# Two transformer blocks with mixed attention, feed-forwards and memory cross-attention

A Trainium2 kernel in raw Bass, and a series of changes to it. Each change is traced through the code, then its result is given.

`build_chunks` lists the large weight matrices as a sequence of chunks, and `build_plan` turns them into one ordered list of steps for the engines `pe`, `act`, `dve` and `pool`. Each chunk is split into a high and a low part by `hi` and `lo` in a ring of three slots, two chunks ahead, and `mm` multiplies it in two parts, with `hook` placing attention and recurrence steps of the queued chains between and after them. `run` emits each engine's steps in plan order, and every step adds one to its engine's semaphore, so `at(...)` names a step by its count. Steps other than `hi` and `lo` on `act`, `dve` and `pool` first wait for all earlier steps of their own engine. Across engines the steps wait on those counts, and `plan.take` records which reader must release a PSUM bank before it is written again.

## The inputs

The reference program's inputs, by name, type and shape:

~~~text
x: float32 [1, 256, 1024]
mem: float32 [1, 256, 1024]
norm_mix: float32 [1, 1024]
w_in: float32 [1, 1024, 8204]
fox_fbias: float32 [1, 4]
fox_qnorm: float32 [1, 128]
fox_knorm: float32 [1, 128]
gdn_conv: float32 [1, 4, 1536]
gdn_a_log: float32 [1, 4]
gdn_dt_bias: float32 [1, 4]
gdn_onorm: float32 [1, 128]
gate_bias: float32 [1, 3072]
w_oa: float32 [1, 512, 1024]
w_ob: float32 [1, 512, 1024]
w_oc: float32 [1, 512, 1024]
w_out: float32 [1, 1024, 1024]
norm_xq: float32 [1, 1024]
norm_mem: float32 [1, 1024]
w_mq: float32 [1, 1024, 512]
w_mkv: float32 [1, 1024, 1024]
mq_norm: float32 [1, 128]
mk_norm: float32 [1, 128]
w_mo: float32 [1, 512, 1024]
norm_ffn: float32 [1, 1024]
w_up: float32 [1, 1024, 5632]
ffn_conv: float32 [1, 3, 5632]
ffn_conv_b: float32 [1, 5632]
w_down: float32 [1, 2816, 1024]
mem_2: float32 [1, 256, 1024]
ffn1_pre_g_2: float32 [1, 1024]
ffn1_w_gate_2: float32 [1, 1024, 2816]
ffn1_w_up_2: float32 [1, 1024, 2816]
ffn1_w_down_2: float32 [1, 2816, 1024]
ffn1_post_g_2: float32 [1, 1024]
mix_pre_g_2: float32 [1, 1024]
w_in_2: float32 [1, 1024, 2048]
pool_w_2: float32 [1, 4, 128, 128]
pool_scale_2: float32 [1, 512]
w_out_2: float32 [1, 1024, 1024]
mix_post_g_2: float32 [1, 1024]
xa_pre_g_2: float32 [1, 1024]
mem_g_2: float32 [1, 1024]
xa_wq_2: float32 [1, 1024, 1024]
xa_wkv_2: float32 [1, 1024, 2048]
xa_wo_2: float32 [1, 1024, 1024]
xa_post_g_2: float32 [1, 1024]
ffn2_pre_g_2: float32 [1, 1024]
ffn2_w_gate_2: float32 [1, 1024, 2816]
ffn2_w_up_2: float32 [1, 1024, 2816]
ffn2_w_down_2: float32 [1, 2816, 1024]
ffn2_post_g_2: float32 [1, 1024]
~~~

## The kernel

This version passes the check below. Parts that the changes do not touch are left out, as marked.

~~~python
from contextlib import ExitStack
import numpy as np
import concourse.bass as bass
from concourse import mybir
F32 = mybir.dt.float32
F32R = mybir.dt.float32r
ALU = mybir.AluOpType
ACT = mybir.ActivationFunctionType
AX_X = mybir.AxisListType.X
P = 128
T = 256
NT = T // P
D = 1024
KD = D // P
HD = 128
NH = 4
DFF = 2816
KF = DFF // P
EPS = 1e-6
NEG = -1e30
CH = 64
RING = 3
LEAD = 2
FQ, FK, FV, FF = 0, 512, 1024, 1536
GQ = 1540
GB = GQ + 3 * 512
GA = GB + 4
GZ = GA + 4
SQ = GZ + 512
SK, SV = SQ + 512, SQ + 1024
GATES = SQ + 3 * 512
# ... lines 32 to 45 left out
class Plan:
    def __init__(self):
        self.steps, self.number, self.engine = [], {}, {}
        self.count = {"pe": 0, "act": 0, "dve": 0, "pool": 0}
        self.chunks, self.bank_read, self.bank_wait, self.ready, self.fresh = [], {}, {}, {}, {}
    def add(self, engine, name, *args):
        self.count[engine] += 1
        self.steps.append((engine, name, args))
        self.number[(name, *args)] = self.count[engine]
        self.engine[name] = engine
    def take(self, user, banks, reader):
        self.bank_wait[user] = [r for r in dict.fromkeys(self.bank_read.get(b) for b in banks) if r]
        for b in banks:
            self.bank_read[b] = reader
def build_chunks(w):
    out = []
    def kpn(a):
        return a.rearrange("(k p) n -> p k n", p=P)
    def cols(name, c0, x, banks, evac, **k):
        out.append(dict(kind="A", srcs=[((0, 256), kpn(w[name][:, c0:c0 + 256]))], x=x, banks=banks, evac=evac, **k))
    def vals(name, c0, x, evac, **k):
        for half in range(2):
            out.append(dict(kind="V", half=half, srcs=[((0, 512), kpn(w[name][512 * half:512 * half + 512, c0:c0 + 512]))],
                            x=x, banks=(2, 3), evac=evac if half else None, **k))
    def rows(name, n, x, evac):
        for j in range(n):
            out.append(dict(kind="R", j=j, last=j == n - 1, srcs=[((0, 1024), kpn(w[name][256 * j:256 * j + 256, :]))],
                            x=x, banks=(4, 5, 6, 7), evac=evac if j == n - 1 else None, name=name))
# ... lines 74 to 94 left out
    for i in range(12):
        cols(win, GATES + 256 * i, "x", (turn % 2,), "gate", i=i)
        turn += 1
    for br, name in ((2, "w_oc"), (0, "w_oa"), (1, "w_ob")):
        for i in range(2):
            out.append(dict(kind="O", srcs=[((0, 512), kpn(w[name][:, 512 * i:512 * i + 512]))], x="y%d" % br, br=br,
                            i=i, banks=(2 * i, 2 * i + 1), evac="gated"))
    rows("w_out", 4, "x", "resid")
    for i in range(2):
        cols("w_mkv", 256 * i, "m1", (i,), "copy", to="mk", i=i)
    for i in range(2):
        cols("w_mq", 256 * i, "x", (i,), "copy", to="mq", i=i)
    vals("w_mkv", 512, "m1", "vcopy", to="mv")
    def xa_k(i):
        cols("xa_wkv_2", 256 * i, "m2", (i % 2,), "copy", to="xk", i=i)
    def xa_v(i):
        vals("xa_wkv_2", 1024 + 512 * i, "m2", "vcopy", to="xv%d" % i)
    xa_k(0)
    xa_k(1)
    rows("w_mo", 2, "ym", "resid")
    xa_k(2)
    def ffn(f, gate, up, down, c_up):
        for i in range(KF // 2):
            b = 2 * ((KF // 2 - 1 - i) % 4)
            cols(gate, 256 * i, "x", (b,), None, f=f, i=i, part="gate")
            cols(up, c_up + 256 * i, "x", (b + 1,), "ffn", f=f, i=i, part="up")
        rows(down, KF // 2, "h%d" % f, "resid" if f == 0 else "post")
    ffn(0, "w_up", "w_up", "w_down", DFF)
    xa_k(3)
    ffn(1, "ffn1_w_gate_2", "ffn1_w_up_2", "ffn1_w_down_2", 0)
    xa_v(0)
    win = "w_in_2"
    for i in range(4):
        cols(win, 256 * i, "x", (i % 2,), "copy", to="qk", i=i)
    vals(win, 1024, "x", "vcopy", to="bv")
    for i in range(2):
        cols(win, 1536 + 256 * i, "x", (i % 2,), "copy", to="pin", i=i)
    rows("w_out_2", 4, "y5", "post")
    xa_v(1)
    for i in range(4):
        cols("xa_wq_2", 256 * i, "x", (i % 2,), "copy", to="xq", i=i)
    rows("xa_wo_2", 4, "y5", "post")
    ffn(2, "ffn2_w_gate_2", "ffn2_w_up_2", "ffn2_w_down_2", 0)
    for c in out:
        c.setdefault("name", "")
    return out
def build_plan(chunks):
    pl = Plan()
    pl.chunks = chunks
    n = len(chunks)
    side = []
    ready = {f"y{br}": [("yl", br)] for br in range(3)}
    ready["ym"] = [("ol", "mem", 2), ("ol", "mem", 3)]
    def hook(k=1):
        for chain in list(side):
            for _ in range(k):
                if chain:
                    for s in chain.pop(0):
                        place(s)
        side[:] = [chain for chain in side if chain]
    def place(s):
        if callable(s):
            s()
        else:
            pl.add(*s)
    def drain():
        while side:
            hook()
    def split(c):
        if c < n:
            pl.add("act", "hi", c)
            pl.add("dve", "lo", c)
    def mm(c, k=1):
        ch = chunks[c]
        if ch["x"][0] == "h":
            pl.ready[c] = [("fl", int(ch["x"][1]), ch["j"])]
        elif ch["x"] in ("x", "m1", "m2"):
            pl.ready[c], pl.fresh[c] = [], ready[ch["x"]]
            ready[ch["x"]] = None
        else:
            pl.ready[c] = ready[ch["x"]]
        split(c + LEAD)
        ev = ch["evac"]
        end = {"conv": ("cv_add", c), "copy": ("copy", c), "vcopy": ("copy", c), "gz": ("copy", c), "gate": ("copy", c),
               "rows": ("rows0",), "gated": ("gated", c), "resid": ("resid", c), "post": ("post2", c)}
        if ch["kind"] in "AOS":
            if "f" in ch:
                reader = ("cd", ch["i"]) if ch["f"] == 0 else ("fm" if ch["part"] == "up" else "fs", ch["f"], ch["i"])
            else:
                reader = end[ev]
            pl.take(("mm", c, 0), ch["banks"], reader)
        elif ch["kind"] == "V" and ch["half"] == 0:
            pl.take(("mm", c, 0), ch["banks"], ("copy", c + 1))
        elif ch["kind"] == "R" and ch["j"] == 0:
            e = c
            while not chunks[e]["last"]:
                e += 1
            pl.take(("mm", c, 0), ch["banks"], end[chunks[e]["evac"]][:1] + (e, 1))
        pl.add("pe", "mm", c, 0)
        hook(k)
        pl.add("pe", "mm", c, 1)
        if ev == "rows":
            pl.add("dve", "rows0")
        elif ev == "conv":
            pl.add("act", "cv_mul", c)
            pl.add("dve", "cv_add", c)
            pl.add("act", "cv_silu", c)
        elif ev in ("copy", "vcopy", "gz", "gate"):
            pl.add("act", "copy", c)
        elif ev == "gated":
            pl.add("dve", "gated", c)
        elif ev == "resid":
            for t in range(NT):
                pl.add("dve", "resid", c, t)
        elif ev == "post":
            pl.add("act", "post1", c)
            for t in range(NT):
                pl.add("dve", "post2", c, t)
        elif ev == "ffn":
            f, i = ch["f"], ch["i"]
            if f == 0:
                pl.add("act", "ca", i)
                pl.add("dve", "cd", i)
            pl.add("act", "fs", f, i)
            pl.add("dve", "fm", f, i)
            pl.add("act", "fh", f, i)
            pl.add("dve", "fl", f, i)
        hook(k)
    def norm(name, into="x"):
        for t in range(NT):
            pl.add("act", "ns", name, t)
        pl.add("act", "nr", name)
        for t in range(NT):
            pl.add("dve", "nd", name, t)
        for j in range(4):
            pl.take(("nt", name, j), (j,), ("nl", name, j))
            pl.add("pe", "nt", name, j)
            pl.add("act", "nh", name, j)
            pl.add("dve", "nl", name, j)
        ready[into] = ("nl", name)
    def hn(job):
        return [[("act", "hn_sq", job), ("pe", "hn_sum", job), ("act", "hn_r", job), ("dve", "hn_mul", job)]]
    def gdn(t):
        c = [[("pe", "g_dec", t), ("dve", "g_mask", t), ("act", "g_exp", t)],
             [("pe", "g_kk", t), ("dve", "g_m", t), ("pool", "g_eye", t)],
             [("pe", "g_turn", t), ("act", "g_kb", t), ("dve", "g_vb", t)]]
        c += [[("pool", "l_mask", t, 0), ("pe", "l_u", t, 0), ("dve", "l_upd", t, 0)]]
        for l in range(1, 6):
            c += [[("pool", "l_mask", t, l), ("pe", "l_u", t, l), ("act", "l_uc", t, l)],
                  [("pe", "l_x", t, l), ("dve", "l_upd", t, l)]]
        c += [[("pe", "g_uw", t), ("dve", "g_u", t), ("act", "g_w", t)],
# ... lines 246 to 249 left out
        return c
    def attend(kind, h):
        lane = kind, h
        return [[("pe", "sc", *lane), ("dve", "sm", *lane), ("act", "ex", *lane), ("dve", "pn", *lane)],
                [("pe", "pt", *lane), ("act", "pc", *lane)],
                [("pe", "pv", *lane), ("act", "oc", *lane)] + ([] if kind == "fox" else [("dve", "ol", *lane)])]
    def stick(h):
        return [[("pe", "z_s", h), ("act", "z_e", h), ("dve", "z_lk", h)],
                [("pe", "z_rc", h), ("dve", "z_w", h), ("act", "z_x", h)],
                [("pe", "z_o", h), ("act", "z_oc", h)]]
# ... lines 260 to 285 left out
    for j in ("fq0", "fq1", "fk0", "fk1"):
        b += hn(j)
    side.append(b)
    mm(c)
    mm(c + 1)
    c += 2
    for h in range(NH):
        b += attend("fox", h)
    if not any(chain is b for chain in side):
        side.append(b)
    for _ in range(6):
        mm(c)
        c += 1
    for h in range(NH):
        b += stick(h)
    if not any(chain is b for chain in side):
        side.append(b)
    for _ in range(2):
        mm(c)
        c += 1
    pl.add("act", "gzs")
    for _ in range(12):
        mm(c)
        c += 1
    while b:
        hook(1)
    pl.add("act", "gsig")
    for br in (2, 0):
        pl.add("act", "yh", br)
        pl.add("dve", "yl", br)
        for _ in range(2):
            mm(c)
            c += 1
    drain()
    pl.add("act", "yh", 1)
    pl.add("dve", "yl", 1)
    for _ in range(2):
        mm(c)
        c += 1
    for q in range(4):
        pl.add("dve", "mix", q)
        pl.add("act", "mixh", q)
        pl.add("dve", "mixl", q)
    ready["x"] = ("mixl",)
    pl.add("pool", "mem_load")
    mm(c)
    mm(c + 1)
    norm("norm_mem", "m1")
    mm(c + 2)
    mm(c + 3)
    c += 4
    mm(c)
    mm(c + 1)
    c += 2
    norm("norm_xq")
    for j in ("mk0", "mk1"):
        side.append(hn(j))
    pl.add("pool", "mem2_load")
    for _ in range(2):
        mm(c)
        c += 1
    drain()
    side.append(hn("mq0") + hn("mq1"))
    mm(c)
    mm(c + 1)
    c += 2
    drain()
    norm("mem_g_2", "m2")
    for lane in range(2):
        side.append(attend("mem", lane) + attend("mem", lane + 2))
    mm(c)
    mm(c + 1)
# ... lines 358 to 363 left out
    c += 1
    norm("norm_ffn")
    pl.add("pool", "gain_load", 0)
    for _ in range(KF + KF // 2):
# ... lines 368 to 371 left out
    c += 1
    norm("ffn1_pre_g_2")
    for _ in range(KF + KF // 2):
        mm(c)
        c += 1
    pl.add("act", "tables", "mix")
    mm(c)
    mm(c + 1)
    c += 2
    pl.add("pool", "gain_load", 1)
    norm("mix_pre_g_2")
    pl.add("pool", "pool_tables")
    for _ in range(4):
        mm(c)
        c += 1
    mm(c)
    c += 1
    for lane in range(2):
        side.append(sum((attend("moba", h) for h in range(lane, 8, 2)), []))
    for _ in range(3):
        mm(c)
        c += 1
    for g in range(4):
        pl.add("dve", "pl_win", g)
        hook()
    drain()
    for g in range(4):
        pl.add("pe", "pl_mm", g)
        pl.add("act", "pl_h", g)
        pl.add("dve", "pl_l", g)
    ready["y5"] = [("ol", "moba", 6), ("ol", "moba", 7), ("pl_l", 3)]
    for _ in range(4):
        mm(c)
        c += 1
    mm(c)
    mm(c + 1)
    c += 2
    pl.add("pool", "gain_load", 2)
    norm("xa_pre_g_2")
    for _ in range(4):
        mm(c)
        c += 1
    for lane in range(2):
        side.append(attend("xa", lane) + attend("xa", lane + 2))
    drain()
    ready["y5"] = [("ol", "xa", 2), ("ol", "xa", 3)]
    for _ in range(4):
        mm(c)
        c += 1
    pl.add("pool", "gain_load", 3)
    norm("ffn2_pre_g_2")
    for _ in range(KF + KF // 2):
        mm(c)
# ... lines 425 to 427 left out
def two_blocks_kernel(nc, w, out):
# ... lines 429 to 431 left out
    with ExitStack() as fixed:
        def sb(name, shape, dt=F32, stack=fixed):
            return stack.enter_context(nc.sbuf_tensor(name, shape, dt))
# ... lines 435 to 516 left out
        CA = [sb(f"CA{i}", [P, 2, 512], stack=r3) for i in range(2)]
        SG = [sb(f"SG{i}", [P, 512], stack=r3) for i in range(2)]
# ... lines 519 to 533 left out
        banks = fixed.enter_context(nc.psum_tensor("banks", [P, 8, 512], F32))
        def bank(i):
            return banks[:, i, :]
        def sem(name):
            return fixed.enter_context(nc.semaphore(name))
        pe_done, act_done, dve_done, pool_done = (sem(s) for s in ("pe_done", "act_done", "dve_done", "pool_done"))
        DONE = {"pe": pe_done, "act": act_done, "dve": dve_done, "pool": pool_done}
# ... lines 541 to 544 left out
        def at(name, *args):
            return plan.number[(name, *args)]
# ... lines 547 to 550 left out
        N_PAR = 2
        LOG_EXP = "natural_log_exp_and_others"
        last = {ch["name"]: c for c, ch in enumerate(chunks) if ch["kind"] == "R"}
        LAST_ROWS = {"norm_xq": last["w_out"], "norm_ffn": last["w_mo"], "ffn1_pre_g_2": last["w_down"],
                     "mix_pre_g_2": last["ffn1_w_down_2"], "xa_pre_g_2": last["w_out_2"], "ffn2_pre_g_2": last["xa_wo_2"]}
        NORM_BEFORE = {"norm_xq": "norm_mem", "mem_g_2": "norm_xq", "norm_ffn": "mem_g_2", "ffn1_pre_g_2": "norm_ffn"}
        LAST_NORM = {last["ffn1_w_down_2"]: "ffn1_pre_g_2", last["w_out_2"]: "mix_pre_g_2", last["xa_wo_2"]: "xa_pre_g_2",
                     last["ffn2_w_down_2"]: "ffn2_pre_g_2"}
        POSTS = [c for c, ch in enumerate(chunks) if ch["evac"] == "post"]
        def width(ch):
            return {"A": 256, "S": 256, "V": 512, "O": 512, "R": 1024}[ch["kind"]]
        def chunk_of(to, i):
            return max(c for c, ch in enumerate(chunks)
                       if (ch.get("to") == to or ch["evac"] == to) and (i is None or ch.get("i") == i))
        def pair(f, i):
            cg, cu = (c for c, ch in enumerate(chunks) if ch.get("f") == f and ch.get("i") == i)
            return cg, cu
        def run(e, engine, steps):
            n = 0
            for eng, name, args in plan.steps:
                if eng != engine:
                    continue
                if n and engine != "pe" and name not in ("hi", "lo"):
                    e.wait_ge(DONE[engine], n)
                steps[name](*args)
                n += 1
        def gate_row(i):
            return gates[0:4, i, :]
# ... lines 579 to 584 left out
        XHL = {"x": (xh, xl), "m1": (mh, ml), "m2": (m2h, m2l), "ym": (y2h, y2l), "y5": (y5h, y5l),
# ... lines 586 to 588 left out
        NORM = {"norm_mix": (x, xh, xl), "norm_xq": (x, xh, xl), "norm_ffn": (x, xh, xl), "norm_mem": (memx, mh, ml),
                "ffn1_pre_g_2": (x, xh, xl), "mix_pre_g_2": (x, xh, xl), "xa_pre_g_2": (x, xh, xl),
                "ffn2_pre_g_2": (x, xh, xl), "mem_g_2": (memx, m2h, m2l)}
        TO = {"fq": fq_, "fk": fk_, "sq": sq_, "sk": sk_, "mk": mk_, "mq": mq_, "qk": qk_, "xk": xk_, "xq": qk_,
              "pin": pin, "fv": fv_, "sv": sv_, "mv": mv_, "bv": bv_, "xv0": xv_[:, :, 0:512], "xv1": xv_[:, :, 512:1024]}
        def pcolumn(name, i=0):
            return pcol[:, COL[name] + i:COL[name] + i + 1]
        HN = {}
# ... lines 597 to 605 left out
        HN_BEFORE = {}
        for jobs in (("gq0", "gk0", "gq1", "gk1", "go0", "go1"), ("fq0", "fq1", "fk0", "fk1"), ("mk0", "mk1", "mq0", "mq1")):
            HN_BEFORE |= dict(zip(jobs[1:], jobs))
        FACTOR = {"fox": 1.0, "mem": float(HD) ** -0.5, "moba": 64.0 ** -0.5, "xa": 256.0 ** -0.5}
        SLOPE = [2.0 ** (-(h + 1)) for h in range(8)]
        def lane(kind, h):
            l = 1 if kind == "fox" else h % 2
            s, pt = {"fox": (S1, PT1), "mem": (S2[l], PT2[l])}.get(kind, (S5[l], PT5[l]))
            return s, pt, 4 + 2 * l, 5 + 2 * l, nmx[l], rsm[l], rrc[l]
        def before(kind, h):
            d = 1 if kind == "fox" else 2
            return h - d if h >= d else None
        def values(kind, h):
            return {"fox": lambda: fv_[:, :, h * HD:(h + 1) * HD], "mem": lambda: mv_[:, :, h * HD:(h + 1) * HD],
                    "moba": lambda: bv_[:, :, h * 64:(h + 1) * 64], "xa": lambda: xv_[:, :, h * 256:(h + 1) * 256]}[kind]()
        def mat(t):
            return t[:, :].rearrange("p (a b) -> p a b", a=2) if len(t.shape) == 2 else t.rearrange("p h t -> p (h t)").rearrange("p (a b) -> p a b", a=2)
        def per_head(t):
            return t.rearrange("p (h e) -> p h e", h=NH)
        def flat(t):
            return t.rearrange("p a b -> p (a b)") if len(t.shape) == 3 else t
# ... lines 627 to 645 left out
        def _(pool):
            linked = [0]
            def link(ins):
                linked[0] += 1
                ins.then_inc(pool_link, 1)
                pool.wait_ge(pool_link, linked[0])
            def select(outp, inp, pattern, base, cm, fill, op=ALU.is_ge):
                return pool.affine_select(out=outp, in_=inp, pattern=pattern, compare_op=op, fill=fill,
                                          base=base, channel_multiplier=cm)
            def consts():
                link(pool.memset(ident[:, :], 0.0))
                link(select(ident[:, :], ident[:, :], [[-1, P]], 0, 1, 1.0, ALU.not_equal))
                link(pool.memset(ones[:, :], 1.0))
                pool.memset(eps, EPS).then_inc(pool_done, 1)
            def consts2():
                link(pool.memset(sel[:, :, :], 0.0))
# ... lines 662 to 676 left out
                for l in range(6):
# ... lines 678 to 684 left out
                    small_block = big
                ins.then_inc(pool_done, 1)
            def g_eye(t):
                if t:
                    pool.wait_ge(dve_done, at("r_s", 0, 1))
                    pool.wait_ge(pe_done, at("g_uw", 0))
                eye = ident[:, :].unsqueeze(1).to_broadcast([P, NH, P])
                pool.tensor_copy(gX[:, :, :], eye)
                pool.tensor_copy(gY[:, :, :], eye).then_inc(pool_done, 1)
            def l_mask(t, l):
                pool.wait_ge(dve_done, at("g_m", t))
                if l >= 2:
# ... lines 697 to 701 left out
                pool.tensor_tensor(gMs[l % 2][:, :, :], gM[:, :, :], lev[:, l, :].unsqueeze(1).to_broadcast([P, NH, P]),
                                   ALU.mult).then_inc(pool_done, 1)
            def mem_load():
                pool.wait_ge(dve_done, at("mixl", 3))
                pool.dma_start(memx[:, :, :], w["mem"].rearrange("(t p) d -> p t d", p=P)).then_inc(mem_in, 16)
                pool.memset(small[:, 60:61], 0.0).then_inc(pool_done, 1)
            def gain_load(i):
                if i:
# ... lines 710 to 713 left out
                pool.dma_start(gain[:, :], w[name].to_broadcast([P, D])).then_inc(gains_in, 16)
                pool.memset(small[:, 61:62], 0.0).then_inc(pool_done, 1)
            def mem2_load():
                pool.wait_ge(dve_done, at("nd", "norm_mem", 1))
                pool.dma_start(memx[:, :, :], w["mem_2"].rearrange("(t p) d -> p t d", p=P)).then_inc(mem2_in, 16)
                pool.memset(small[:, 62:63], 0.0).then_inc(pool_done, 1)
            def pool_tables():
                pool.wait_ge(dve_done, at("nl", "mix_pre_g_2", 3))
                pool.dma_start(poolw[:, :, :], w["pool_w_2"].rearrange("(g c) d -> c g d", c=P)).then_inc(pw_in, 16)
                link(pool.iota(dist[:, :, :], [[P, NT], [-1, T]], 0, 1, allow_small_or_imprecise_dtypes=True))
                link(select(dist[:, :, :], dist[:, :, :], [[P, NT], [-1, T]], 0, 1, -NEG))
                link(pool.iota(rcnt[:, :, :], [[0, 4], [1, T]], 1, 0, allow_small_or_imprecise_dtypes=True))
                for g in range(4):
                    ins = pool.tensor_scalar(rcnt[:, g, :], rcnt[:, g, :], float(2 << g), None, ALU.min)
                ins.then_inc(pool_done, 1)
            run(pool, "pool", locals())
        @block.tensor
        def _(pe):
            def params():
                pe.wait_ge(par_in, 16 * N_PAR)
                pe.wait_ge(pool_done, at("consts"))
                for j in range(3):
                    ins = pe.transpose(bank(4)[:, j * P:(j + 1) * P], prow[:, j, :], ident[:, :])
                ins.then_inc(pe_done, 1)
            def mm(c, part):
                ch = chunks[c]
                slot, (Xh, Xl), b = c % RING, XHL[ch["x"]], ch["banks"]
                if part == 0:
                    pe.wait_ge(dve_done, at("lo", c))
                    for step in plan.ready[c]:
                        pe.wait_ge(DONE[plan.engine[step[0]]], at(*step))
                    for step in plan.bank_wait.get(("mm", c, 0), []):
                        pe.wait_ge(DONE[plan.engine[step[0]]], at(*step))
                n = width(ch)
                wh, wl = (t[slot][:, :].rearrange("p (k n) -> p k n", n=n) for t in (whi, wlo))
                if ch["kind"] in "SA":
                    if ch["kind"] == "S":
                        cols_, o = slice(0, P), bank(b[0])[:, 0:T]
                        ks = range(4 * part, 4 * part + 4)
                    else:
                        cols_, o = slice(part * P, (part + 1) * P), bank(b[0])[:, part * T:(part + 1) * T]
                        ks = range(KD)
                    for k in ks:
                        if k % 2 == 0 and part == 0 and c in plan.fresh and plan.fresh[c]:
                            pe.wait_ge(dve_done, at(*plan.fresh[c], k // 2))
                        for i, (a, v) in enumerate(((wh, Xh), (wh, Xl), (wl, Xh))):
                            ins = pe.matmul(o, a[:, k, cols_], v[:, k, :],
                                            start=(k == 0 and i == 0), stop=(k == KD - 1 and i == 2))
                elif ch["kind"] == "O":
                    for m in range(2):
                        o = (2 * part + m) * P
                        for k in range(NH):
                            for i, (a, v) in enumerate(((wh, Xh), (wh, Xl), (wl, Xh))):
                                ins = pe.matmul(bank(b[part])[:, m * T:(m + 1) * T], a[:, k, o:o + P], v[:, k, :],
                                                start=(k == 0 and i == 0), stop=(k == NH - 1 and i == 2))
                elif ch["kind"] == "V":
                    for kk in range(2 * part, 2 * part + 2):
                        k = 4 * ch["half"] + kk
                        if k % 2 == 0 and c in plan.fresh and plan.fresh[c]:
                            pe.wait_ge(dve_done, at(*plan.fresh[c], k // 2))
                        for t in range(NT):
                            for i, (v, a) in enumerate(((Xh, wh), (Xh, wl), (Xl, wh))):
                                ins = pe.matmul(bank(b[t]), v[:, k, t * P:(t + 1) * P], a[:, kk, :],
                                                start=(k == 0 and i == 0), stop=(k == KD - 1 and i == 2))
                else:
                    k = 2 * ch["j"] + part
                    if ch["name"] == "w_out" and part == 0:
                        pe.wait_ge(dve_done, at("mixl", ch["j"]))
                    for t in range(NT):
                        for nb in range(2):
                            for i, (v, a) in enumerate(((Xh, wh), (Xh, wl), (Xl, wh))):
                                ins = pe.matmul(bank(b[2 * t + nb]), v[:, k, t * P:(t + 1) * P], a[:, part, nb * 512:(nb + 1) * 512],
                                                start=(k == 0 and i == 0), stop=(ch["last"] and part == 1 and i == 2))
                ins.then_inc(pe_done, 1)
# ... lines 788 to 821 left out
            def g_dec(t):
                pe.wait_ge(dve_done, at("hn_mul", "gk1"))
                pe.wait_ge(pool_done, at("consts2"))
                if t:
                    pe.wait_ge(act_done, at("r_oc", 0, 1))
# ... lines 827 to 852 left out
            def l_u(t, l):
                pe.wait_ge(pool_done, at("l_mask", t, l))
                if l:
                    pe.wait_ge(dve_done, at("l_upd", t, l - 1))
# ... lines 857 to 908 left out
            def sc(kind, h):
                s_, pt_, b, *_ = lane(kind, h)
                p = before(kind, h)
                if p is not None:
                    pe.wait_ge(act_done, at("oc", kind, p))
                    if kind != "fox":
                        pe.wait_ge(dve_done, at("ol", kind, p))
                if kind == "fox":
                    pe.wait_ge(dve_done, at("hn_mul", "fk1"))
                    pe.wait_ge(pool_done, at("consts2"))
                elif kind == "mem":
                    pe.wait_ge(dve_done, at("hn_mul", "mq1"))
                elif kind == "moba":
                    pe.wait_ge(act_done, at("copy", chunk_of("qk", 3)))
                else:
                    pe.wait_ge(act_done, at("copy", chunk_of("xq", 3)))
                for t in range(NT):
                    q = slice(t * P, (t + 1) * P)
                    o = bank(b)[:, t * T:(t + 1) * T]
                    if kind == "fox":
                        pe.matmul(o, fq_[:, h, q], fk_[:, h, :], start=True, stop=False)
                        pe.matmul(o, cf[0:4, q], sel[0:4, h, :], start=False, stop=False)
                        ins = pe.matmul(o, sel[0:4, h, 0:P], ncf[0:4, :], start=False, stop=True)
                    elif kind == "mem":
                        ins = pe.matmul(o, mq_[:, h, q], mk_[:, h, :], start=True, stop=True)
# ... lines 934 to 940 left out
            def pt(kind, h):
                s_, pt_, b0, b, *_ = lane(kind, h)
                pe.wait_ge(dve_done, at("pn", kind, h))
                p = before(kind, h)
# ... lines 945 to 951 left out
            def pv(kind, h):
                s_, pt_, b, *_ = lane(kind, h)
                pe.wait_ge(act_done, at("pc", kind, h))
                if kind in ("mem", "xa", "moba", "fox"):
                    pe.wait_ge(act_done, at("copy", chunk_of({"mem": "mv", "xa": "xv1", "moba": "bv", "fox": "fv"}[kind], None)))
                v = values(kind, h)
                r0 = 64 * (h % 2) if kind == "moba" else 0
# ... lines 959 to 964 left out
            def z_s(h):
                if h:
                    pe.wait_ge(act_done, at("z_oc", h - 1))
                else:
                    pe.wait_ge(act_done, at("oc", "fox", NH - 1))
                    pe.wait_ge(act_done, at("copy", chunk_of("sk", 1)))
                pe.matmul(bank(6)[:, 0:T], sk_[:, h, 0:P], sq_[:, h, :], start=True, stop=True)
                pe.matmul(bank(6)[:, T:T + P], sk_[:, h, P:T], sq_[:, h, P:T], start=True, stop=True).then_inc(pe_done, 1)
# ... lines 973 to 979 left out
            def z_o(h):
                pe.wait_ge(act_done, at("z_x", h))
                pe.wait_ge(act_done, at("copy", chunk_of("sv", None)))
                pe.matmul(bank(6)[:, 0:T], sv_[:, 0, h * HD:(h + 1) * HD], S1[:, 0:T], start=True, stop=False)
                pe.matmul(bank(6)[:, P:T], sv_[:, 1, h * HD:(h + 1) * HD], S1[:, T:T + P], start=False, stop=True).then_inc(pe_done, 1)
# ... lines 985 to 993 left out
        def _(act):
            linked = [0]
            def link(ins):
                linked[0] += 1
                ins.then_inc(act_link, 1)
                act.wait_ge(act_link, linked[0])
            nc.scalar.preload_act_table_set(LOG_EXP)
            def tables(phase):
                ins = nc.scalar.preload_act_table_set(LOG_EXP)
                act.activation(small[:, 59:60], eps, ACT.Copy).then_inc(act_done, 1)
# ... lines 1004 to 1023 left out
            def nr(name):
                act.wait_ge(pool_done, at("consts"))
                link(act.activation(rn, ms, ACT.Ln, bias=eps, scale=1.0 / D))
                act.activation(rn, rn, ACT.Exp, scale=-0.5).then_inc(act_done, 1)
# ... lines 1028 to 1042 left out
            def rows4():
                act.wait_ge(dve_done, at("rows3"))
                act.activation(EGC, gc[:, :], ACT.Exp)
                act.activation(ETAIL, TAIL, ACT.Exp).then_inc(act_done, 1)
            def cv_mul(c):
# ... lines 1048 to 1053 left out
                ins.then_inc(act_done, 1)
            def cv_silu(c):
                i = chunks[c]["i"]
                act.wait_ge(dve_done, at("cv_add", c))
                d = (gq_, gk_, gv_)[i // 2][:, 2 * (i % 2):2 * (i % 2) + 2, :]
                act.activation(d, d, ACT.Silu).then_inc(act_done, 1)
            def copy(c):
                ch = chunks[c]
                act.wait_ge(pe_done, at("mm", c, 1))
# ... lines 1063 to 1071 left out
                else:
                    if ch["i"] == 0:
                        act.wait_ge(dve_done, at("rows7"))
                        act.wait_ge(pool_done, at("consts2"))
                    for m in range(2):
                        f = 2 * ch["i"] + m
# ... lines 1078 to 1080 left out
            def gzs():
                act.activation(gz_[:, :, :], gz_[:, :, :], ACT.Silu)
                nc.scalar.preload_act_table_set(LOG_EXP)
                act.activation(small[:, 59:60], eps, ACT.Copy).then_inc(act_done, 1)
            def gsig():
                for br in (2, 0, 1):
                    g = gates[:, 8 * br:8 * br + 8, :]
# ... lines 1088 to 1102 left out
            def g_exp(t):
                act.wait_ge(dve_done, at("g_mask", t))
                act.activation(gM[:, :, :], gM[:, :, :], ACT.Exp)
                act.activation(gAT[:, :, :], gAT[:, :, :], ACT.Exp).then_inc(act_done, 1)
# ... lines 1107 to 1113 left out
            def l_uc(t, l):
                act.wait_ge(pe_done, at("l_u", t, l))
                act.activation(gU[:, :, :], per_head(bank(4)), ACT.Copy).then_inc(act_done, 1)
            def g_w(t):
                act.wait_ge(pe_done, at("g_uw", t))
                act.activation(gU[:, :, :], per_head(bank(5)), ACT.Copy).then_inc(act_done, 1)
            def g_egc(t):
                act.wait_ge(pe_done, at("g_bc", t))
                act.activation(gX[:, :, :], per_head(bank(4)), ACT.Exp).then_inc(act_done, 1)
            def r_oc(t, j):
                act.wait_ge(pe_done, at("r_o", t, j))
                s = slice(t * P + j * CH, t * P + (j + 1) * CH)
                act.activation(gq_[:, :, s], bank(5)[:, 0:NH * CH].rearrange("p (h e) -> p h e", h=NH), ACT.Copy).then_inc(act_done, 1)
# ... lines 1127 to 1168 left out
            def z_x(h):
                act.wait_ge(dve_done, at("z_w", h))
                act.activation(S1[:, 0:T + P], S1[:, 0:T + P], ACT.Exp).then_inc(act_done, 1)
            def z_oc(h):
                act.wait_ge(pe_done, at("z_o", h))
                act.activation(sq_[:, h, :], bank(6)[:, 0:T], ACT.Copy).then_inc(act_done, 1)
            def yh(br):
                act.wait_ge(pe_done, at("z_o", NH - 1))
                act.wait_ge(dve_done, at("hn_mul", "fk1"))
                if br == 1:
                    act.wait_ge(dve_done, at("hn_mul", "go1"))
                act.activation(ybh[br][:, :, :], (fq_, gq_, sq_)[br][:, :, :], ACT.Copy).then_inc(act_done, 1)
            def mixh(q):
                act.wait_ge(dve_done, at("mix", q))
                act.activation(xh[:, 2 * q:2 * q + 2, :], gates[:, 2 * q:2 * q + 2, :], ACT.Copy).then_inc(act_done, 1)
            def ca(i):
                cg, cu = pair(0, i)
                act.wait_ge(pe_done, at("mm", cu, 1))
                if i >= 2:
                    act.wait_ge(dve_done, at("fm", 0, i - 2))
                for a, c in enumerate((cg, cu)):
                    for m in range(2):
# ... lines 1191 to 1193 left out
                ins.then_inc(act_done, 1)
            def fs(f, i):
                cg, cu = pair(f, i)
                if i >= 2:
                    act.wait_ge(dve_done, at("fl", f, i - 2))
                if f == 0:
                    act.wait_ge(dve_done, at("cd", i))
# ... lines 1201 to 1204 left out
                ins.then_inc(act_done, 1)
            def fh(f, i):
                act.wait_ge(dve_done, at("fm", f, i))
                act.activation(hh[:, 2 * i:2 * i + 2, :], mat(SG[i % 2]), ACT.Copy).then_inc(act_done, 1)
            def post1(c):
# ... lines 1210 to 1218 left out
            def pl_h(g):
                act.wait_ge(pe_done, at("pl_mm", g))
                act.activation(y5h[:, 4 + g, :], bank(4 + g)[:, 0:T], ACT.Copy, scale=pcolumn("pool_scale_2", g)).then_inc(act_done, 1)
            run(act, "act", locals())
        @block.vector
        def _(dve):
            linked = [0]
            def link(ins):
                linked[0] += 1
                ins.then_inc(dve_link, 1)
                dve.wait_ge(dve_link, linked[0])
            def lo(c):
                dve.wait_ge(act_done, at("hi", c))
                dve.tensor_tensor(wlo[c % RING][:, :], raw[c % RING][:, :], whi[c % RING][:, :], ALU.subtract).then_inc(dve_done, 1)
            def params_c():
                dve.wait_ge(pe_done, at("params"))
                link(dve.tensor_copy(pcol[:, :], bank(4)[:, 0:3 * P]))
                dve.tensor_scalar(gsc, pcolumn("fox_qnorm"), float(HD) ** -0.5, None, ALU.mult).then_inc(dve_done, 1)
            def nd(name, t):
                dst = xs1 if name == "norm_mix" else xs
# ... lines 1239 to 1248 left out
            def rows0():
                dve.wait_ge(pe_done, at("mm", chunk_of("rows", None), 1))
                dve.tensor_copy(R12, bank(chunks[chunk_of("rows", None)]["banks"][0])[0:12, 0:T]).then_inc(dve_done, 1)
            def rows1():
                dve.wait_ge(pe_done, at("rows0p"))
# ... lines 1254 to 1275 left out
            def rows5():
                dve.wait_ge(act_done, at("rows4"))
                dve.tensor_tensor(BEGC, BETA, EGC, ALU.mult).then_inc(dve_done, 1)
# ... lines 1279 to 1294 left out
            def hn_mul(job):
                dst, sq, rr, b, g, inv, f, gate = HN[job]
                dve.wait_ge(act_done, at("hn_r", job))
                ins = dve.scalar_tensor_tensor(dst, dst, g if g is not None else f, mat(rr), ALU.mult, ALU.mult)
                if gate is not None:
                    dve.wait_ge(act_done, at("copy", chunk_of("gz", 1)))
                    link(ins)
                    ins = dve.tensor_tensor(dst, dst, gate, ALU.mult)
                ins.then_inc(dve_done, 1)
            def g_mask(t):
# ... lines 1305 to 1314 left out
                for h in range(NH):
                    ins = dve.scalar_tensor_tensor(gM[:, h, :], gM[:, h, :], gcols[:, t, 0, h:h + 1], strict[:, :], ALU.mult, ALU.mult)
                ins.then_inc(dve_done, 1)
            def g_vb(t):
                dve.wait_ge(pe_done, at("g_turn", t))
                for h in range(NH):
                    ins = dve.tensor_scalar(gVb[:, h, :], bank(5)[:, h * P:(h + 1) * P], gcols[:, t, 0, h:h + 1], None, ALU.mult)
                ins.then_inc(dve_done, 1)
            def l_upd(t, l):
                dve.wait_ge(pool_done, at("l_mask", t, l))
                if l == 0:
                    dve.wait_ge(pe_done, at("l_u", t, 0))
                    dve.tensor_tensor(gX[:, :, :], gX[:, :, :], gMs[0][:, :, :], ALU.subtract)
                else:
                    dve.wait_ge(pe_done, at("l_x", t, l))
                    if l < 5:
                        dve.tensor_tensor(gX[:, :, :], gX[:, :, :], per_head(bank(5)), ALU.subtract)
                dve.tensor_tensor(gY[:, :, :], gY[:, :, :], per_head(bank(4)), ALU.subtract).then_inc(dve_done, 1)
            def g_u(t):
                dve.wait_ge(pe_done, at("g_uw", t))
                dve.wait_ge(pool_done, at("l_mask", t, 5))
                dve.tensor_copy(gM[:, :, :], per_head(bank(4))).then_inc(dve_done, 1)
            def g_qg(t):
# ... lines 1338 to 1351 left out
            def sm(kind, h):
# ... lines 1353 to 1360 left out
                elif kind == "moba":
                    dve.wait_ge(pool_done, at("pool_tables"))
                    link(dve.scalar_tensor_tensor(mat(s_), dist[:, :, :], -SLOPE[h] / FACTOR[kind], v, ALU.mult, ALU.add))
                    v = mat(s_)
# ... lines 1365 to 1397 left out
            def z_w(h):
# ... lines 1399 to 1401 left out
                for o in (0, T):
                    ins = dve.tensor_tensor(S1[:, o:o + P], S1[:, o:o + P], sba[:, :], ALU.add)
                ins.then_inc(dve_done, 1)
            def yl_(br):
                dve.wait_ge(act_done, at("yh", br))
                dve.tensor_tensor(ybl[br][:, :, :], (fq_, gq_, sq_)[br][:, :, :], ybh[br][:, :, :], ALU.subtract).then_inc(dve_done, 1)
            def gated(c):
                ch = chunks[c]
                dve.wait_ge(pe_done, at("mm", c, 1))
                dve.wait_ge(act_done, at("copy", chunk_of("gate", 11)))
                for q in range(2):
                    g = gates[:, 8 * ch["br"] + 4 * ch["i"] + 2 * q:8 * ch["br"] + 4 * ch["i"] + 2 * q + 2, :]
                    ins = dve.tensor_tensor(g, g, bank(ch["banks"][q]).rearrange("p (a b) -> p a b", a=2), ALU.mult)
                ins.then_inc(dve_done, 1)
            def mix(q):
                g = [gates[:, 8 * br + 2 * q:8 * br + 2 * q + 2, :] for br in range(3)]
                link(dve.tensor_tensor(g[0], g[0], g[1], ALU.add))
                dve.tensor_tensor(g[0], g[0], g[2], ALU.add).then_inc(dve_done, 1)
            def mixl(q):
# ... lines 1421 to 1434 left out
            def cd(i):
                dve.wait_ge(act_done, at("ca", i))
                for s in (1, 2):
                    for a, c in enumerate(pair(0, i)):
                        for m in range(2):
                            d = CA[i % 2][:, a, m * T + s:(m + 1) * T]
# ... lines 1441 to 1445 left out
                ins.then_inc(dve_done, 1)
            def fm(f, i):
                dve.wait_ge(act_done, at("fs", f, i))
                if f == 0:
                    other = CA[i % 2][:, 1, :]
# ... lines 1451 to 1453 left out
                dve.tensor_tensor(SG[i % 2][:, :], SG[i % 2][:, :], other, ALU.mult).then_inc(dve_done, 1)
            def fl(f, i):
                dve.wait_ge(act_done, at("fh", f, i))
                dve.tensor_tensor(hl[:, 2 * i:2 * i + 2, :], mat(SG[i % 2]), hh[:, 2 * i:2 * i + 2, :], ALU.subtract).then_inc(dve_done, 1)
            def pl_win(g):
                dve.wait_ge(act_done, at("copy", chunk_of("pin", 1)))
                dve.wait_ge(pool_done, at("pool_tables"))
                cur = pin[:, g, :]
                if g == 0:
                    link(dve.reciprocal(rcnt.rearrange("p g t -> p (g t)"), rcnt.rearrange("p g t -> p (g t)")))
                for l in range(g + 1):
                    s, nxt = 1 << l, win[:, l % 2, :]
                    dve.tensor_copy(nxt[:, 0:s], cur[:, 0:s])
                    link(dve.tensor_tensor(nxt[:, s:T], cur[:, s:T], cur[:, 0:T - s], ALU.add))
                    cur = nxt
                link(dve.tensor_tensor(cur, cur, rcnt[:, g, :], ALU.mult))
                dve.tensor_tensor(pin[:, g, :], cur, pin[:, g, :], ALU.subtract).then_inc(dve_done, 1)
            def pl_l(g):
                dve.wait_ge(act_done, at("pl_h", g))
# ... lines 1473 to 1477 left out
def kernel(**inputs):
# ... lines 1479 to 1490 left out
    for name, a in flat.items():
        a = np.ascontiguousarray(a)
        arrays[f"in_{name}"] = a
        w[name] = nc.dram_tensor(f"in_{name}", a.shape, mybir.dt.from_np(a.dtype), kind="ExternalInput").ap()
    out = nc.dram_tensor("out", (T, D), F32, kind="ExternalOutput").ap()
# ... lines 1496 to 1499 left out
~~~

## The check

Each version is built for the chip and then run in the instruction-level simulator with its race detector on. The run must end, and the outputs must be finite and agree with the reference within bounds. A version can fail by a data race (a PSUM bank conflict among them), a semaphore race, a deadlock, NaN or inf, wrong values, a read of memory that it has not written, or a refusal by the build. The simulator fills memory that was never written with NaN and refuses most reads of bytes that still belong to an earlier tile.

## Change 1, to the kernel above

This one passes the check and is taken as given; some later changes start from it.

~~~diff
--- before.py
+++ after.py
@@ -124,9 +124,9 @@
     ffn(1, "ffn1_w_gate_2", "ffn1_w_up_2", "ffn1_w_down_2", 0)
     xa_v(0)
     win = "w_in_2"
-    for i in range(4):
-        cols(win, 256 * i, "x", (i % 2,), "copy", to="qk", i=i)
     vals(win, 1024, "x", "vcopy", to="bv")
+    for n, i in enumerate((0, 2, 1, 3)):
+        cols(win, 256 * i, "x", (n % 2,), "copy", to="qk", i=i)
     for i in range(2):
         cols(win, 1536 + 256 * i, "x", (i % 2,), "copy", to="pin", i=i)
     rows("w_out_2", 4, "y5", "post")
@@ -142,7 +142,7 @@
     pl = Plan()
     pl.chunks = chunks
     n = len(chunks)
-    side = []
+    side, late = [], []
     ready = {f"y{br}": [("yl", br)] for br in range(3)}
     ready["ym"] = [("ol", "mem", 2), ("ol", "mem", 3)]
     def hook(k=1):
@@ -170,7 +170,8 @@
             pl.ready[c] = [("fl", int(ch["x"][1]), ch["j"])]
         elif ch["x"] in ("x", "m1", "m2"):
             pl.ready[c], pl.fresh[c] = [], ready[ch["x"]]
-            ready[ch["x"]] = None
+            if ch["kind"] != "V" or ch["half"]:
+                ready[ch["x"]] = None
         else:
             pl.ready[c] = ready[ch["x"]]
         split(c + LEAD)
@@ -190,6 +191,9 @@
             while not chunks[e]["last"]:
                 e += 1
             pl.take(("mm", c, 0), ch["banks"], end[chunks[e]["evac"]][:1] + (e, 1))
+        for s in late:
+            pl.add(*s)
+        late.clear()
         pl.add("pe", "mm", c, 0)
         hook(k)
         pl.add("pe", "mm", c, 1)
@@ -198,7 +202,7 @@
         elif ev == "conv":
             pl.add("act", "cv_mul", c)
             pl.add("dve", "cv_add", c)
-            pl.add("act", "cv_silu", c)
+            late.append(("act", "cv_silu", c))
         elif ev in ("copy", "vcopy", "gz", "gate"):
             pl.add("act", "copy", c)
         elif ev == "gated":
@@ -722,9 +726,10 @@
                 pool.dma_start(poolw[:, :, :], w["pool_w_2"].rearrange("(g c) d -> c g d", c=P)).then_inc(pw_in, 16)
                 link(pool.iota(dist[:, :, :], [[P, NT], [-1, T]], 0, 1, allow_small_or_imprecise_dtypes=True))
                 link(select(dist[:, :, :], dist[:, :, :], [[P, NT], [-1, T]], 0, 1, -NEG))
-                link(pool.iota(rcnt[:, :, :], [[0, 4], [1, T]], 1, 0, allow_small_or_imprecise_dtypes=True))
+                link(pool.iota(rcnt[:, :, 0:16], [[0, 4], [1, 16]], 1, 0, allow_small_or_imprecise_dtypes=True))
                 for g in range(4):
-                    ins = pool.tensor_scalar(rcnt[:, g, :], rcnt[:, g, :], float(2 << g), None, ALU.min)
+                    pool.memset(rcnt[:, g, 16:T], 1.0 / (2 << g))
+                    ins = pool.tensor_scalar(rcnt[:, g, 0:16], rcnt[:, g, 0:16], float(2 << g), None, ALU.min)
                 ins.then_inc(pool_done, 1)
             run(pool, "pool", locals())
         @block.tensor
@@ -919,9 +924,9 @@
                 elif kind == "mem":
                     pe.wait_ge(dve_done, at("hn_mul", "mq1"))
                 elif kind == "moba":
-                    pe.wait_ge(act_done, at("copy", chunk_of("qk", 3)))
+                    pe.wait_ge(act_done, at("copy", chunk_of("qk", 2 + h // 4)))
                 else:
-                    pe.wait_ge(act_done, at("copy", chunk_of("xq", 3)))
+                    pe.wait_ge(act_done, at("copy", chunk_of("xq", h)))
                 for t in range(NT):
                     q = slice(t * P, (t + 1) * P)
                     o = bank(b)[:, t * T:(t + 1) * T]
@@ -1408,7 +1413,7 @@
             def gated(c):
                 ch = chunks[c]
                 dve.wait_ge(pe_done, at("mm", c, 1))
-                dve.wait_ge(act_done, at("copy", chunk_of("gate", 11)))
+                dve.wait_ge(act_done, at("gsig"))
                 for q in range(2):
                     g = gates[:, 8 * ch["br"] + 4 * ch["i"] + 2 * q:8 * ch["br"] + 4 * ch["i"] + 2 * q + 2, :]
                     ins = dve.tensor_tensor(g, g, bank(ch["banks"][q]).rearrange("p (a b) -> p a b", a=2), ALU.mult)
@@ -1460,7 +1465,7 @@
                 dve.wait_ge(pool_done, at("pool_tables"))
                 cur = pin[:, g, :]
                 if g == 0:
-                    link(dve.reciprocal(rcnt.rearrange("p g t -> p (g t)"), rcnt.rearrange("p g t -> p (g t)")))
+                    link(dve.reciprocal(rcnt[:, :, 0:16], rcnt[:, :, 0:16]))
                 for l in range(g + 1):
                     s, nxt = 1 << l, win[:, l % 2, :]
                     dve.tensor_copy(nxt[:, 0:s], cur[:, 0:s])
~~~

## Change 2, to the kernel above

~~~diff
--- before.py
+++ after.py
@@ -1321,7 +1321,7 @@
                     ins = dve.tensor_scalar(gVb[:, h, :], bank(5)[:, h * P:(h + 1) * P], gcols[:, t, 0, h:h + 1], None, ALU.mult)
                 ins.then_inc(dve_done, 1)
             def l_upd(t, l):
-                dve.wait_ge(pool_done, at("l_mask", t, l))
+                dve.wait_ge(pool_done, at("g_eye", t))
                 if l == 0:
                     dve.wait_ge(pe_done, at("l_u", t, 0))
                     dve.tensor_tensor(gX[:, :, :], gX[:, :, :], gMs[0][:, :, :], ALU.subtract)
~~~

The change makes `l_upd` wait on `pool_done` for `g_eye` of its `t` in place of `l_mask` of its `t` and `l`. Two things are to be checked: whether `l_upd` at level 0 is ordered after the `l_mask` write of `gMs[0]` through its wait on `l_u`, and whether every `l_upd` stays ordered against the pool's writes of `gX` and `gY`.

`l_mask` writes `gMs[l % 2]` on `pool`, and `l_upd` reads `gMs[0]` only in its `l == 0` branch. That branch waits on `pe_done` for `at("l_u", t, 0)`. `l_u` itself begins with `pe.wait_ge(pool_done, at("l_mask", t, l))`, so its increment comes after the mask is written. The chain pool, pe, dve orders the read without a direct wait. For `l` from 1 to 5 the step reads `gY` and bank 4, below 5 also `gX` and bank 5, and no `gMs` at all.

`g_eye` copies the identity into `gX` and `gY` and adds its one increment on the second copy; `l_upd` now waits for exactly that step of its own `t`. In `gdn`, `g_eye` is planned before `l_mask` at level 0, so the `l_u` chain covers it as well. In the other direction, `g_eye` for `t` of 1 waits for `r_s` of `t` 0 on `dve`, and `run` makes every such `dve` step wait for the earlier ones, all six `l_upd` among them. `g_u` keeps its own wait for `l_mask` at level 5 before it overwrites `gM`.

Verdict: it passes the check.

Result: the version passed the check.

## Change 3, to the kernel above

~~~diff
--- before.py
+++ after.py
@@ -384,11 +384,9 @@
     for _ in range(4):
         mm(c)
         c += 1
-    mm(c)
-    c += 1
     for lane in range(2):
         side.append(sum((attend("moba", h) for h in range(lane, 8, 2)), []))
-    for _ in range(3):
+    for _ in range(4):
         mm(c)
         c += 1
     for g in range(4):
~~~

The change queues the moba attention chains before the first value chunk's `mm` instead of after it. Two things are to be checked: whether each `pv` that `hook` places comes after both parts of the `mm` that feeds the `bv` `copy` it waits for, and whether each moba `sc` comes after the matmuls behind the `qk` `copy` it waits for.

The chunks here run `qk` 0 to 3, value half 0, value half 1, `pin` 0 and 1. The chains are now queued after the four `qk` chunks, and each `mm` calls `hook` twice, popping one group per chain. During half 0 the first call places `sc` to `pn` and the second `pt` and `pc`. The first call of half 1 therefore places the third group, `pv`, `oc` and `ol` for heads 0 and 1, between `mm` parts 0 and 1.

`pv` waits on `act_done` for `copy` of `chunk_of("bv", None)`, the larger index, which is half 1. That `copy` is planned after part 1 and waits for `at("mm", c, 1)` on `pe_done`. Part 1 stands behind `pv` on `pe`, so `pv` needs `copy`, `copy` needs part 1, and part 1 cannot start before `pv`. On `act` the two `oc` steps stand before `copy` as well, so `pv` of head 0 lacks three increments, none of which can come.

The `sc` waits are harmless: they name `copy` of `qk` 3, whose matmuls are all issued before the chains exist. The deadlock is at `pv`.

Verdict: it deadlocks.

Result: the version deadlocked.

~~~text
DeadlockException: Deadlock detected!
simulate(): machine quiescent with 15 timeline(s) still parked — deadlock:
  Core 0: ACT waits for PE, PE waits for ACT.
  Core 0: ACT is stuck at I-10552 (Activation, kernel.py:1151): pe_done (Sem100) is 382 and must be >= 383. PE I-6902 (Matmult, kernel.py:961) would add 1, but comes 1 instruction after I-6901, where PE is stuck; 142 more instructions would add to it.
  Core 0: PE is stuck at I-6901 (Matmult, kernel.py:961): act_done (Sem101) is 390 and must be >= 393. ACT I-10552 (Activation, kernel.py:1151) would add 1, but ACT is stuck at it; 129 more instructions would add to it.
  Core 0: SP is stuck at I-323 (DMACopy, kernel.py:638): dve_done (Sem102) is 341 and must be >= 348. DVE I-12288 (TensorTensor, kernel.py:1385) would add 1, but DVE is stuck at it; 126 more instructions would add to it.
[cut]
~~~

## Change 4, on top of change 1

~~~diff
--- before.py
+++ after.py
@@ -219,17 +219,23 @@
             if f == 0:
                 pl.add("act", "ca", i)
                 pl.add("dve", "cd", i)
-            pl.add("act", "fs", f, i)
-            pl.add("dve", "fm", f, i)
-            pl.add("act", "fh", f, i)
-            pl.add("dve", "fl", f, i)
+            rest = [("act", "fs", f, i), ("dve", "fm", f, i), ("act", "fh", f, i), ("dve", "fl", f, i)]
+            if f == 0:
+                late.extend(rest)
+            else:
+                for s in rest:
+                    pl.add(*s)
         hook(k)
     def norm(name, into="x"):
+        norm_scale(name)
+        norm_turn(name, into)
+    def norm_scale(name):
         for t in range(NT):
             pl.add("act", "ns", name, t)
         pl.add("act", "nr", name)
         for t in range(NT):
             pl.add("dve", "nd", name, t)
+    def norm_turn(name, into):
         for j in range(4):
             pl.take(("nt", name, j), (j,), ("nl", name, j))
             pl.add("pe", "nt", name, j)
@@ -313,10 +319,11 @@
         c += 1
     while b:
         hook(1)
-    pl.add("act", "gsig")
     for br in (2, 0):
         pl.add("act", "yh", br)
         pl.add("dve", "yl", br)
+        if br == 2:
+            pl.add("act", "gsig")
         for _ in range(2):
             mm(c)
             c += 1
@@ -334,9 +341,10 @@
     pl.add("pool", "mem_load")
     mm(c)
     mm(c + 1)
-    norm("norm_mem", "m1")
     mm(c + 2)
+    norm_scale("norm_mem")
     mm(c + 3)
+    norm_turn("norm_mem", "m1")
     c += 4
     mm(c)
     mm(c + 1)
@@ -388,11 +396,9 @@
     for _ in range(4):
         mm(c)
         c += 1
-    mm(c)
-    c += 1
     for lane in range(2):
         side.append(sum((attend("moba", h) for h in range(lane, 8, 2)), []))
-    for _ in range(3):
+    for _ in range(4):
         mm(c)
         c += 1
     for g in range(4):
@@ -412,11 +418,11 @@
     c += 2
     pl.add("pool", "gain_load", 2)
     norm("xa_pre_g_2")
-    for _ in range(4):
+    for i in range(4):
         mm(c)
         c += 1
-    for lane in range(2):
-        side.append(attend("xa", lane) + attend("xa", lane + 2))
+        if i < 2:
+            side.append(attend("xa", i) + attend("xa", i + 2))
     drain()
     ready["y5"] = [("ol", "xa", 2), ("ol", "xa", 3)]
     for _ in range(4):
@@ -1413,7 +1419,7 @@
             def gated(c):
                 ch = chunks[c]
                 dve.wait_ge(pe_done, at("mm", c, 1))
-                dve.wait_ge(act_done, at("gsig"))
+                dve.wait_ge(act_done, at("copy", chunk_of("gate", 11)))
                 for q in range(2):
                     g = gates[:, 8 * ch["br"] + 4 * ch["i"] + 2 * q:8 * ch["br"] + 4 * ch["i"] + 2 * q + 2, :]
                     ins = dve.tensor_tensor(g, g, bank(ch["banks"][q]).rearrange("p (a b) -> p a b", a=2), ALU.mult)
@@ -1465,7 +1471,7 @@
                 dve.wait_ge(pool_done, at("pool_tables"))
                 cur = pin[:, g, :]
                 if g == 0:
-                    link(dve.reciprocal(rcnt[:, :, 0:16], rcnt[:, :, 0:16]))
+                    link(dve.reciprocal(rcnt.rearrange("p g t -> p (g t)"), rcnt.rearrange("p g t -> p (g t)")))
                 for l in range(g + 1):
                     s, nxt = 1 << l, win[:, l % 2, :]
                     dve.tensor_copy(nxt[:, 0:s], cur[:, 0:s])
~~~

The change delays the first feed-forward's tail, moves `gsig`, splits `norm_mem`, starts attention chains earlier, makes `gated` wait on the last gate `copy`, and takes the reciprocal over all of `rcnt`. Two things are to be checked: whether `gsig` is ordered before every `gated` access of `gates`, and whether `rcnt` columns 16 to `T` hold reciprocal counts when `pl_win` multiplies by them.

The `act` order is now `yh` 2, `gsig`, and then `hi` of chunk `c + 2`, which `split` adds at the start of `mm(c)`. On `dve`, `lo` of `c + 2` precedes `gated` of `c` and begins with `dve.wait_ge(act_done, at("hi", c))` for its own chunk. That count lies one past `gsig`, so `gated` starts after it although its own wait names only the last gate `copy`. The chunks of branches 0 and 1 come later on the same queue. The order holds.

`pool_tables` sets `rcnt[:, g, 0:16]` to counts and fills `rcnt[:, g, 16:T]` by `memset` with `1.0 / (2 << g)`, that is 1/2, 1/4, 1/8 and 1/16, which are reciprocals already. The changed line runs `dve.reciprocal` over the flattened view of all four rows of 256 columns. Columns 0 to 15 become right, but the other 240 turn back into 2, 4, 8 and 16.

`pl_win` multiplies `cur` by `rcnt[:, g, :]` over all `T` columns. From column 16 on the window means are 4, 16, 64 and 256 times too large, and they enter `pin` and then `y5`.

Verdict: it gives wrong values.

Result: the version gave wrong values.

~~~text
output 0 (1, 256, 1024): relative error 7.323e-01 (under 2e-2 is asked for); farthest at (0, 17, 758): -438.0157775878906 for 105.982666015625
~~~

## Change 5, on top of change 1

~~~diff
--- before.py
+++ after.py
@@ -219,17 +219,23 @@
             if f == 0:
                 pl.add("act", "ca", i)
                 pl.add("dve", "cd", i)
-            pl.add("act", "fs", f, i)
-            pl.add("dve", "fm", f, i)
-            pl.add("act", "fh", f, i)
-            pl.add("dve", "fl", f, i)
+            rest = [("act", "fs", f, i), ("dve", "fm", f, i), ("act", "fh", f, i), ("dve", "fl", f, i)]
+            if f == 0:
+                late.extend(rest)
+            else:
+                for s in rest:
+                    pl.add(*s)
         hook(k)
     def norm(name, into="x"):
+        norm_scale(name)
+        norm_turn(name, into)
+    def norm_scale(name):
         for t in range(NT):
             pl.add("act", "ns", name, t)
         pl.add("act", "nr", name)
         for t in range(NT):
             pl.add("dve", "nd", name, t)
+    def norm_turn(name, into):
         for j in range(4):
             pl.take(("nt", name, j), (j,), ("nl", name, j))
             pl.add("pe", "nt", name, j)
@@ -317,6 +323,8 @@
     for br in (2, 0):
         pl.add("act", "yh", br)
         pl.add("dve", "yl", br)
+        if br == 2:
+            pl.add("act", "gsig")
         for _ in range(2):
             mm(c)
             c += 1
@@ -334,9 +342,10 @@
     pl.add("pool", "mem_load")
     mm(c)
     mm(c + 1)
-    norm("norm_mem", "m1")
     mm(c + 2)
+    norm_scale("norm_mem")
     mm(c + 3)
+    norm_turn("norm_mem", "m1")
     c += 4
     mm(c)
     mm(c + 1)
@@ -388,11 +397,9 @@
     for _ in range(4):
         mm(c)
         c += 1
-    mm(c)
-    c += 1
     for lane in range(2):
         side.append(sum((attend("moba", h) for h in range(lane, 8, 2)), []))
-    for _ in range(3):
+    for _ in range(4):
         mm(c)
         c += 1
     for g in range(4):
@@ -412,11 +419,11 @@
     c += 2
     pl.add("pool", "gain_load", 2)
     norm("xa_pre_g_2")
-    for _ in range(4):
+    for i in range(4):
         mm(c)
         c += 1
-    for lane in range(2):
-        side.append(attend("xa", lane) + attend("xa", lane + 2))
+        if i < 2:
+            side.append(attend("xa", i) + attend("xa", i + 2))
     drain()
     ready["y5"] = [("ol", "xa", 2), ("ol", "xa", 3)]
     for _ in range(4):
~~~

The change delays the first feed-forward's tail through `late`, plans `gsig` behind the first `yl`, splits `norm_mem` around a `w_out` chunk, and queues the moba and xa chains earlier. Two things are to be checked: whether every `sc` and `pv` follows on `pe` the matmuls behind the `copy` it waits for, and whether `gsig` is ordered before every `gated` access of `gates`.

The moba chains now start inside `mm` of `qk` 1. Their first `sc` waits for `copy` of `qk` 2, already issued, and `pv` for `bv`, issued earlier still. Heads 4 and 5 reach `sc` at the seventh `hook`, inside `pin` 1, after `qk` 3. For xa, heads 0 and 1 start one chunk after their own. Heads 2 and 3 reach `sc` in the second `hook` of `xq` 2 and 3, which follows part 1 and `copy` of that chunk. Every wait points backwards.

For `gsig` the diff only adds `if br == 2:` with a `pl.add("act", "gsig")`. The line `pl.add("act", "gsig")` ahead of `for br in (2, 0):` is untouched, so `plan.steps` holds the step twice. `plan.number` keeps the second count, and `gated` waits for that one, so both passes come before every `gated`.

Each pass binds `g = gates[:, 8 * br:8 * br + 8, :]` for all three branches, the same 24 planes. The second therefore works on gates already finished. A sigmoid, as the name says, maps values between 0 and 1 into roughly 0.5 to 0.73, so `gated` multiplies every branch by wrong factors.

Verdict: it gives wrong values.

Result: the version gave wrong values.

~~~text
output 0 (1, 256, 1024): relative error 1.079e+00 (under 2e-2 is asked for); farthest at (0, 35, 767): -324.2375793457031 for 432.14788818359375
~~~
